# A change to a kernel

A Trainium2 kernel in Tile. Each change is traced through the code before it is run; then its result is given, and at the end why.

## The reference

~~~python
import numpy as np
def setup_inputs():
    m, k, n = 4096, 4096, 4096
    return {
        "a": np.random.randn(m, k).astype(np.float32),
        "b": np.random.randn(k, n).astype(np.float32),
        "bias": np.random.randn(n).astype(np.float32),
    }
def reference(a: np.ndarray, b: np.ndarray, bias: np.ndarray) -> np.ndarray:
    return np.tanh(np.matmul(a, b) + bias)
import numpy as _np_drawn
_drawn = setup_inputs
def setup_inputs():
    _np_drawn.random.seed(43460892)
    return _drawn()
~~~

## The kernel

This version passes the check below. Parts that the changes do not touch are left out, as marked.

~~~python
import heapq
from bisect import bisect_left, insort
from contextlib import ExitStack
import concourse.bass as bass
import concourse.tile as tile
from concourse import mybir
from concourse._compat import with_exitstack
from concourse.bass import ds
P = 128
QP = 32
NB = 512
NH = NB // 2
NCW = 2 * NB
T = 16
TB = 4
TP = T // 2
G = 2
WARM = 24
fp32 = mybir.dt.float32
fp16 = mybir.dt.float16
pair32 = mybir.dt.uint32
ADD = mybir.AluOpType.add
SUB = mybir.AluOpType.subtract
TANH = mybir.ActivationFunctionType.Tanh
PLACES = 51
UNITS = {"big": 4, "out": 2, "half": 1}
TWO = 1
KEPT = (('a11', 'a12'), ('s1', 'a22', 's4'), ('a11', 'a12', 's3', 's2', 's1', 'a22', 's4'), ())
NEAR = 11.0
REACH = 20.0
ORDER = ((2, 3, 4, 5, 6, 7), (7, 0, 4, 2, 6, 1, 3, 5), (2, 1, 4, 0, 3, 5, 6, 7), (7, 6, 5, 4, 3, 2, 1, 0))
LASTING = ((), (), (), ())
# ... lines 33 to 39 stand in the diff
KEEP_AT = (0, 1)
NAT_LEAD = 3.0
# ... lines 42 to 48 stand in the diff
RING = 8
DMA = {"POOL": (386000.0, 3.6), "LATER": (390000.0, 4.6), "in": (376000.0, 4.4), "out": (380000.0, 4.1), "open": (372000.0, 4.0)}
DMA2 = {"POOL": (386000.0, 3.8), "LATER": (390000.0, 4.6), "in": (376000.0, 4.4), "out": (388000.0, 3.7)}
FIRST_AT = 1.4
WARM_TIME = 7.6
# ... lines 54 to 71 stand in the diff
        self.atoms = range(atoms)
        self.writer, self.readers = {}, {}
        self.users = 0
        self.place = self.tile = None
        self.due = None
    def __getitem__(self, key):
        return self.tile[key]
class Place:
    def __init__(self, whole, at, units, over=None):
        self.whole, self.at, self.units, self.over = whole, at, units, over
        self.box = over.box if over and over.units < 4 else {}
        self.mate = None
class Places:
    def __init__(self, n):
        self.free = {4: [Place(i, 0, 4) for i in range(n)][::-1], 2: [Place(n, 0, 2)], 1: []}
    def room(self):
        return len(self.free[4]), len(self.free[2]), len(self.free[1])
    def take(self, units):
        if not self.free[units]:
            over = self.take(2 * units)
            a, b = (Place(over.whole, over.at + i * units, units, over) for i in range(2))
            a.mate, b.mate, b.box = b, a, a.box
            self.free[units].append(b)
            return a
        return self.free[units].pop()
    def give(self, place):
        line = self.free[place.units]
        if place.mate in line:
            line.remove(place.mate)
            self.give(place.over)
        else:
            line.append(place)
class Bank:
    def __init__(self, index):
        self.index = index
        self.atoms = range(2)
        self.writer, self.readers = {}, {}
        self.pe, self.rest = None, set()
        self.make = self.tile = None
    def __getitem__(self, key):
        if self.tile is None:
            self.tile = self.make(self.index)
        return self.tile[key]
class Op:
    __slots__ = (
        "parts", "n", "eng", "dur", "lag", "emit", "preds", "succs", "bufs", "nbytes", "hw", "soft", "early", "lead", "reach", "far",
        "unsent", "flying", "flow", "wait", "kind",
        "due", "left", "start", "done", "ready",
    )
class Plan:
    LATE = 0.18
    FAR = 50.0
    def __init__(self):
        self.ops = []
        self.bufs = []
        self.last_pe = None
        self.open = 0
    def buf(self, *args, **kw):
        buf = Buf(*args, **kw)
        self.bufs.append(buf)
        return buf
    def add(self, eng, dur, emit, reads=(), writes=(), nbytes=0, hw=True, soft=None, early=0.0, lead=0.0, reach=1e9, after=None):
        early, far = early if isinstance(early, tuple) else (early, self.FAR)
        op = Op()
        op.n, op.eng, op.dur, op.emit = len(self.ops), eng, dur, emit
        op.nbytes, op.hw, op.soft, op.early, op.lead = nbytes, hw, soft, early, lead
        op.parts = 4 if dur > 1 and not hw else 1
        op.reach, op.far = reach, far
        if nbytes:
            kind = "LATER" if not hw and early else ("open", "POOL")[self.open > 0] if not hw else "out" if soft is not None else "in"
            rate, op.wait = (DMA, DMA, DMA2)[self.open][kind]
            op.flow = nbytes / rate
            op.kind = 0 if soft is None else 2 if writes else 1
        op.lag = op.wait + op.flow if nbytes else self.LATE
        preds, seen = set(), {}
        for group, writing in ((reads, False), (writes, True)):
            for access in group:
                buf, atoms = access if isinstance(access, tuple) else (access, access.atoms)
                if isinstance(buf, Bank):
                    if eng == "PE":
                        preds |= buf.rest
                        buf.rest = set()
# ... lines 154 to 161 left out
                for i in atoms:
                    if i in buf.writer:
                        preds.add(buf.writer[i])
                    if writing:
                        preds.update(buf.readers.get(i, ()))
# ... lines 167 to 358 left out
):
# ... lines 360 to 418 left out
    stored, whole = set(), set()
# ... lines 420 to 452 left out
    def natural(pair, kept, own=False, spare=()):
# ... lines 454 to 456 left out
        if own:
            asum(s, "s3", "a11", "a21", SUB)
        asum(s, "s1", "a21", "a22", ADD)
        asum(s, "s2", "s1", "a11", SUB)
        if not own:
            asum(s, "s3", "a11", "a21", SUB, over="a21")
# ... lines 463 to 496 left out
    class Skew:
        low = None
        def __init__(self, name, duo, here=None, low=False):
# ... lines 500 to 510 left out
        def store(self, name, duo):
            move(name, duo, 0, self.y, 0, 2, True, soft=12.0)
            move(name, duo, 2, self.x, 0, 2, True, soft=12.0)
            skewed.add((name, duo))
# ... lines 515 to 520 left out
        keep(d.pairs[s], d.a[s], (name,), spare=(name,) if s else ())
    def sigma(name, duo, pq, soft=6.0):
# ... lines 523 to 526 left out
        move(name, duo, 0, v, 0, 1, True, soft=soft)
        skewed.add((name, duo))
    skewed, held_names, sixth = set(), {}, set()
    def fine_left(pq, name, duo=None, kept=False):
# ... lines 531 to 557 left out
        if kept and (name, duo) not in skewed:
            skewed.add((name, duo))
# ... lines 560 to 670 left out
    def fine(d, right, name, left, const, filler):
        left = fine_left(d.a, left, d.pairs[0] // 2, left in KEPT[d.c] and set(d.pairs) <= early)
# ... lines 673 to 682 left out
        if name == "P1":
# ... lines 684 to 710 left out
        if name != "P1":
# ... lines 712 to 714 left out
        if name != "P1":
            copy(at(sb[1], ALL, LO), at(al, ALL, HI), NH, ((al, (1,)),), ((sb[1], (0,)),))
        fine_product(to["y"][0], to["y"][2], left, right, "p3")
        if name != "P1":
            copy(at(sb[0], ALL, HI), at(be, ALL, LO), NH, ((be, (0,)),), ((sb[0], (1,)),))
            return sb
    def load_bias(c, after=None):
# ... lines 722 to 746 left out
    def work(duo, name, s, part=None, last=True):
        d, c, k, bop, pair = duo, duo.c, duo.k, duo.bop, duo.pairs[s]
        left, right, bank = {
            "P1": ("a11", "b11", D), "P2": ("a12", "b21", D), "P7": ("s3", "t3", I), "P6": ("s2", "t2", Z),
            "P5": ("s1", "t1", C), "P3": ("s4", "b22", C), "P4": ("a22", "t4", Z),
# ... lines 752 to 754 left out
        if name == "P3" and "s4" not in a_:
            asum(a_, "s4", "a12", "s2", SUB, over=None if d.stays else "s2")
            if "s4" in d.put:
                put_by(d, "s4", s)
                if s:
                    sigma("s4", pair // 2, d.a, 12.0)
        t0, nt = (0, T) if part is None or name == "P3" else (part * TP, TP)
        start = name == "P1" or (name == "P7" and part != 1)
        product(bank, a_[left], [bop.get((right, i)) for i in range(4)], t0, nt, start)
        b1 = k["b1"]
        if name == "P1":
            after_p1(d, s, part)
        elif name == "P7":
# ... lines 768 to 771 left out
        elif name == "P6":
            after_p6(d, s, part)
        elif name == "P5":
# ... lines 775 to 777 left out
        elif name == "P2":
# ... lines 779 to 784 left out
        elif name == "P3":
            finish(bank, 2 * pair, c * NCW + NB)
        elif name == "P4":
# ... lines 788 to 834 left out
    def run_duo(d, before):
# ... lines 836 to 840 left out
        def tail(*names):
            if d.last:
                for name, s in names:
                    work(d, name, s)
                for name, s in (("P3", 0), ("P4", 0), ("P3", 1), ("P4", 1)):
                    work(d, name, s)
                return None
            for name, s in (*names, ("P3", 0), ("P4", 0), ("P4", 1)):
                work(d, name, s)
            return lambda: work(d, "P3", 1)
        if d.parts:
# ... lines 852 to 855 left out
            both(d, "P1", "P7", "P6", "P2", "P5", "P4", part=0)
            d.u = [None] * 2
            both(d, "P1", "P7", "P6", "P2", "P5", part=1)
            work(d, "P3", 0, 1)
            work(d, "P4", 0, 1)
            work(d, "P4", 1, 1)
            return lambda: work(d, "P3", 1, 1)
        if d.x == 0:
            both(d, "P1")
            fill()
            both(d, "P7", "P6", "P5")
            return tail(("P2", 0), ("P2", 1))
        fine(d, d.right["P1"], "P1", "a11", edge(d.k, 0), fill)
        for s in range(2):
            after_p1(d, s, None)
        if d.x == 1:
            both(d, "P7", "P6", "P5")
            return tail(("P2", 0), ("P2", 1))
        if d.x == 2:
            d.p7 = fine(d, d.right["P7"], "P7", "s3", None, lambda: work(d, "P6", 0))
            lift(d, 0, None)
            work(d, "P6", 1)
            both(d, "P5")
            return tail(("P2", 0), ("P2", 1))
        d.p5 = [None] * 2
        d.p5 = fine(d, d.right["P5"], "P5", "s1", edge(d.k, 1), lambda: p6_early(d, 0))
        finish_p6(d, 0)
        work(d, "P2", 0)
        d.p7 = fine(d, d.right["P7"], "P7", "s3", None, lambda: work(d, "P6", 1))
        for s in range(2):
            lift(d, s, None)
        return tail(("P2", 1))
# ... lines 888 to 892 left out
        def __init__(self, pq, name, right, duo, kept, const=None):
# ... lines 894 to 909 left out
                tt(at(al, ALL, HI), at(be, ALL, LO), self.edge, ADD, NH, ((be, (0,)), *self.deps), ((al, (1,)),))
            else:
                copy(at(al, ALL, HI), at(be, ALL, LO), NH, ((be, (0,)),), ((al, (1,)),))
            copy(at(self.u), at(be, ALL, LO), NH, ((be, (0,)),), (self.u,))
        def third(self):
            al, be, u = self.al, self.be, self.u
            self.run(be, 0, "p7")
            tt(at(u), at(be, ALL, LO), at(u), SUB, NH, ((be, (0,)), u), (u,))
            self.run(al, 1, "p5")
            tt(at(be, ALL, HI), at(al, ALL, HI), at(u), ADD, NH, ((al, (1,)), u), ((be, (1,)),))
        def fourth(self, between):
            self.run(self.be, 0, "p4")
            between()
            self.run(self.al, 1, "p3")
    class Plain:
        def __init__(self, pq, name, right, pre=None, here=None):
            self.left, self.right, self.pre = [s[name] for s in pq], right, pre
            self.fresh = not pre and not here
            self.here = here or next_banks()
        def run(self, s, part):
            bank = self.here[s]
            if self.pre and not part:
                src, dep = self.pre(s)
                copy(at(bank), src, NB, dep, (bank,))
            left = self.left[s]
            buf, half = left.row(s)[part] if isinstance(left, Skew) else (left, part)
            product(bank, buf, self.right, part * TP, TP, self.fresh and not part, (half - part) * TP)
        def first(self):
            self.run(0, 0)
        def second(self):
            self.run(0, 1)
        def third(self):
            self.run(1, 0)
        def fourth(self, between):
            self.run(1, 1)
            between()
    ring, kept_banks = [3, 1, 0, 2], []
    def next_banks():
        i = next(i for i in ring if i not in kept_banks)
        ring.remove(i)
        ring.append(i)
        return banks[2 * i], banks[2 * i + 1]
    def finish_in(tl, s, row, col, box=None):
        box = box or (tl, (s,))
        act(NB, lambda: nc.scalar.activation(tl[ALL, s], tl[ALL, s], TANH), (box,), (box,), soft=2.0)
        add(
            "SP", 0.34,
            lambda: nc.sync.dma_start(out=out[ds(row * P, P), ds(col, NB)], in_=tl[ALL, s]),
            (box,), (), nbytes=P * NB * 4, soft=1.0,
        )
    def finish_sum(bank, part, s, row, col, box=None):
        box = box or (part, (s,))
        tt(at(part, ALL, s), at(bank), at(part, ALL, s), ADD, NB, (bank, box), (box,), soft=3.0)
        finish_in(part, s, row, col, box)
    def fetch_fine(pq, name, pairs, fine):
        duo = min(pairs) // 2
        if fine and (name, duo) in skewed:
            pq[0][name] = pq[1][name] = Skew(name, duo)
            return
        for s, p in zip(pq, pairs):
            s.update(fetch((name,), p))
    def uppers(c, i, pairs):
        if not set(pairs) <= stored:
            return [upper(p) for p in pairs]
        pq = [{}, {}]
        fetch_fine(pq, "a11", pairs, True)
        fetch_fine(pq, "a12", pairs, i < SECONDS[c])
        return pq
    def lowers(c, pairs, fine):
        duo = min(pairs) // 2
        if not set(pairs) <= whole:
            if all((name, duo) in skewed for name in BASIS):
                return all_skewed(c, duo, pairs, fine)
            return [others(c, p, fine) for p in pairs]
        pq = [{}, {}]
        if "s3" not in held_names[pairs[0]]:
            third(c, pq, pairs, fine)
        for product, name in (("P7", "s3"), ("P6", "s2"), ("P5", "s1"), ("P4", "a22"), ("P3", "s4")):
            if product == "P6" and duo in sixth or name in pq[0]:
                continue
# ... lines 990 to 996 stand in the diff
        have["s2"] = s2 = Skew("s2", duo, low="P6" not in fine and duo not in sixth)
        if "s3" not in held:
            have["s3"] = skew_sum("s3", have["a22"], s2, SUB)
        for name, x, op in (("s1", "a11", ADD), ("s4", "a12", SUB)):
            if name in held:
                have[name] = Skew(name, duo)
                continue
            x = Skew(x, duo)
            have[name] = skew_sum(name, *((s2, x) if op == ADD else (x, s2)), op, x)
        for name in LASTING[c]:
            have[name].store(name, duo)
        for p in pairs:
            held_names[p] = set(LASTING[c])
        return [have, have]
    def third(c, pq, pairs, fine):
        duo = min(pairs) // 2
        after = c + 1 < NC and RISE[c + 1][ORDER[c + 1][::-1].index(duo)] < 4
        if {"P7", "P4"} <= set(fine) and {("a22", duo), ("s2", duo)} <= skewed and not after:
            x = Skew("a22", duo)
            y = Skew("s2", duo)
            for u, v in ((x.y, y.y), (x.x, y.x)):
                tt(at(v), at(u), at(v), SUB, T * P, (u, v), (v,), wide=False)
            for s in pq:
                s["a22"], s["s3"] = x, y
            if "s3" in LASTING[c]:
                move("s3", duo, 0, y.y, 0, 2, True, soft=12.0)
                move("s3", duo, 2, y.x, 0, 2, True, soft=12.0)
                skewed.add(("s3", duo))
        else:
            for s, p in zip(pq, pairs):
                s.update(fetch(("a22", "s2"), p))
                asum(s, "s3", "a22", "s2", SUB, over="s2")
                if "s3" in LASTING[c]:
                    keep(p, s, ("s3",))
        for p in pairs if "s3" in LASTING[c] else ():
            held_names[p].add("s3")
    def upper(pair):
        if pair in stored:
            return fetch(("a11", "a12"), pair)
        s = {}
        for name in ("a11", "a12"):
            natural_tile(pair, name, s, SOFT)
        keep(pair, s, ("a11", "a12"))
        return s
    def others(c, pair, fine):
        if pair in whole:
            return fetch(("s3", "s2", "s1", "a22", "s4"), pair)
        if pair in stored:
            s = fetch(("a22", "s2", "a11", "a12"), pair)
            asum(s, "s3", "a22", "s2", SUB)
            asum(s, "s1", "s2", "a11", ADD, over="a11")
        else:
            s = fetch(("a11", "a12"), pair)
            for name in ("a21", "a22"):
                natural_tile(pair, name, s, SOFT)
            asum(s, "s1", "a21", "a22", ADD)
            asum(s, "s3", "a11", "a21", SUB, over="a21")
            asum(s, "s2", "s1", "a11", SUB, over="a11")
            keep(pair, s, ("a22", "s2"))
            stored.add(pair)
        asum(s, "s4", "a12", "s2", SUB, over="a12")
        if LASTING[c]:
            spare = [name for p, name in (("P7", "s3"), ("P5", "s1"), ("P3", "s4")) if p in fine and name in KEPT[c]]
            keep(pair, s, LASTING[c], spare=spare if pair % 2 else ())
            held_names[pair] = set(LASTING[c])
        return s
    waiting = []
    def step(one, after):
        one.first()
        if waiting:
            waiting.pop()(one.second)
        else:
            one.second()
        def rest(between, later=lambda: None):
            one.third()
            between()
            one.fourth(later)
            for s, bank in enumerate(one.here):
                after(s, bank)
        waiting.append(rest)
# ... lines 1077 to 1085 left out
    def pass_one(c, k, bop, rights, duos, held):
        later, last, on_chip = [], [], {}
        sixth.clear()
        sixth.update(min(p) // 2 for p in duos if THREE[c] and set(p) <= stored)
# ... lines 1090 to 1094 left out
        def six(i, pq, st, pairs, here):
# ... lines 1096 to 1105 left out
            if fine:
                one = Fine(pq, "s2", rights["P6"], duo, "s2" in KEPT[c])
# ... lines 1108 to 1117 left out
        def two(i, pq, st, pairs, here):
            if i < SECONDS[c]:
                step(
                    Fine(pq, "a12", rights["P2"], min(pairs) // 2, "a12" in KEPT[c]),
# ... lines 1122 to 1129 left out
        for i, pairs in enumerate(duos):
            pq = held if i == 0 and held else uppers(c, i, pairs)
            duo = min(pairs) // 2
            one = Fine(pq, "a11", rights["P1"], duo, "a11" in KEPT[c], ramp(k, 0))
# ... lines 1134 to 1157 left out
    def pass_two(c, k, bop, rights, duos, on_chip):
        def pre(tl):
            return lambda s: (at(tl, ALL, s), ((tl, (s,)),))
        def products(i, pairs):
            duo = min(pairs) // 2
            st = on_chip.get(duo)
# ... lines 1164 to 1183 left out
            def after_six(s, bank, st=st, fine=fine):
                if "P6" in fine:
# ... lines 1186 to 1193 left out
            def after_four(s, bank, st=st, pairs=pairs, fine=fine):
                if "P4" in fine:
# ... lines 1196 to 1207 left out
            def after_three(s, bank, cs=cs, pairs=pairs, fine=fine, in_cs=in_cs):
                if "P3" in fine:
# ... lines 1210 to 1212 left out
            for p in ("P7", "P6", "P5", "P4", "P3"):
                if p in fine and p not in rights:
                    name = {"P7": "t3", "P6": "t2", "P5": "t1", "P4": "t4", "P3": "b22"}[p]
                    rights[p] = fine_right(bop, name, LEFT.index(p) < 5 - min(RISE[c][i:]), (NEAR, FARTHER[c]))
            step(make("P7", pq, "s3", "t3"), after_seven)
            yield
            if duo not in sixth:
                step(make("P6", pq, "s2", "t2", start=pre(st)), after_six)
                yield
            step(make("P5", pq, "s1", "t1", ramp(k, 1), lambda s: (at(k["b1"], ALL, s), ((k["b1"], (s,)),))), after_five)
            yield
            step(make("P4", pq, "a22", "t4", start=pre(st)), after_four)
            yield
            one = make("P3", pq, "s4", "b22", start=lambda s, cs=cs, in_cs=in_cs: (at(cs, ALL, s), (in_cs(s),)))
            if ends and "P3" in fine:
# ... lines 1228 to 1244 left out
        def __init__(self, pq, name, right, duo, kept, const=None):
# ... lines 1246 to 1315 left out
    NEEDS = {"P1": (), "P2": ("U1",), "P6": ("U1",), "P7": ("U2",), "P4": ("U3",), "P5": ("U2", "U3"), "P3": ("V",)}
    MAKES = {"P1": "U1", "P6": "U2", "P7": "U3", "P5": "V"}
    LEFTS = {"P1": "a11", "P2": "a12", "P6": "s2", "P7": "s3", "P4": "a22", "P5": "s1", "P3": "s4"}
# ... lines 1319 to 1328 left out
    def hold_name(name, pairs):
        for p in pairs:
            held_names.setdefault(p, set()).add(name)
    def wide_left(name, pairs, lasts):
        pq, duo = [{}, {}], min(pairs) // 2
        if name == "s3" and duo in made_third:
            return made_third.pop(duo)
        if not set(pairs) <= stored:
# ... lines 1337 to 1341 left out
            for s, p in zip(pq, pairs):
# ... lines 1343 to 1345 left out
                asum(s, "s1", "a21", "a22", ADD)
                asum(s, "s3", "a11", "a21", SUB, over="a21")
                asum(s, "s2", "s1", "a11", SUB, over="a11")
                keep(p, s, ("a22", "s2", "s1", "s3"))
                stored.add(p)
            hold_name("s1", pairs)
            hold_name("s3", pairs)
            made_third[duo] = [{"s3": s["s3"]} for s in pq]
            return pq
        if name in BASIS or name in held_names.get(pairs[0], ()):
# ... lines 1356 to 1359 left out
        x, y, op, over = {"s3": ("a22", "s2", SUB, 1), "s1": ("s2", "a11", ADD, 1), "s4": ("a12", "s2", SUB, 0)}[name]
        lasts = lasts and name in WIDE_LASTING
        if {(x, duo), (y, duo)} <= skewed:
            u, v = (shared[duo][0]["s2"] if n == "s2" and duo in shared else Skew(n, duo) for n in (x, y))
            if name == "s1" and SHARED:
# ... lines 1365 to 1372 left out
        mine = shared.get(duo, pq)
# ... lines 1374 to 1383 left out
        if name == "s1" and SHARED:
# ... lines 1385 to 1388 left out
    def wide_pass(c, held):
# ... lines 1390 to 1411 left out
        def prepare(p):
            soon[0] = WIDE_EARLY[p]
            if p == "P1":
                load("b11")
                return split("b11", True)
            if p == "P2":
                load("b21")
                return split("b21", False)
            if p in ("P6", "P7"):
# ... lines 1421 to 1426 left out
                return split("t2", True) if p == "P6" else split("t3", False)
            if p == "P4":
# ... lines 1429 to 1432 left out
            if p == "P5":
# ... lines 1434 to 1438 left out
        order = [[2 * i, 2 * i + 1] for i in WIDE_ORDER]
# ... lines 1440 to 1459 left out
        for i, (p, pairs) in enumerate(seq):
# ... lines 1461 to 1470 left out
        def keep_value(i, v, pairs, tl, behind=None):
# ... lines 1472 to 1530 left out
        for i, (p, pairs) in enumerate(seq):
# ... lines 1532 to 1534 left out
            const = wide_ramp(0) if p == "P1" else wide_ramp(1) if p == "P5" else None
            have = {v: value(v, pairs) for v in NEEDS[p]}
            lasts = c + 2 < NC and (LEFTS[p] in BASIS or LEFTS[p] in WIDE_LASTING)
            pq = held if held and not i else wide_left(LEFTS[p], pairs, c + 2 < NC)
# ... lines 1539 to 1541 left out
            if p == "P1":
# ... lines 1543 to 1546 left out
            elif p in ("P6", "P7"):
# ... lines 1548 to 1552 left out
            else:
                v, r, j = {"P2": ("U1", 0, 0), "P4": ("U3", 1, 0), "P5": ("U3", 1, 1), "P3": ("V", 0, 1)}[p]
                o = have[v] if final[v] else two("o")
                if p == "P5":
                    made = have["U2"] if final["U2"] else two("v")
                def after(
                    s, h, bank, half=None, p=p, o=o, src=have[v], made=made, u2=have.get("U2"), done=done, behind=behind,
                    row=[2 * q + r for q in pairs], col=(c + j) * NCW, last=last,
                ):
                    sum_into(o, src, s, h, bank, half)
                    if p == "P5":
# ... lines 1564 to 1579 left out
    early = set(range(4, NP)) | set(FIRST)
# ... lines 1581 to 1649 left out
    def mms(todo):
        reads, writes, steps = {}, [], []
        for m, j, kt, start, stop in todo:
            h, t = divmod(kt, T)
            reads.setdefault(aq[m, h], set()).add(t // TB)
# ... lines 1655 to 1657 left out
            reads.setdefault(buf, set()).update(atoms)
# ... lines 1659 to 1748 left out
    for p in FIRST:
        s = {f"a{r + 1}{h + 1}": aq[2 * p + r, h] for r in range(2) for h in range(2)}
        asum(s, "s1", "a21", "a22", ADD, soft=2.0)
        asum(s, "s2", "s1", "a11", SUB, over="s1", soft=2.0)
# ... lines 1753 to 1759 left out
    stored |= early if TWO == 1 else set(range(NP))
    k, before, held = k0, None, None
    for c in range(NC):
        duos = [[2 * i, 2 * i + 1] for i in ORDER[c]]
        if c in (WIDE, WIDE + 1):
            if c == WIDE:
# ... lines 1766 to 1768 left out
                wide_pass(c, held)
                before = held = None
# ... lines 1771 to 1774 left out
                whole.update(p for p in range(NP) if held_names.get(p, set()) >= set(HELD))
            continue
        if c >= TWO:
# ... lines 1778 to 1784 left out
            rights["P1"] = fine_right(bop, "b11", True, NEAR)
            if SECONDS[c]:
                rights["P2"] = fine_right(bop, "b21", True, NEAR)
            if before:
                waiting.append(lambda between, before=before: (before(), between()))
            def rest():
                for blk in range(4):
                    for name in ("b12", "b22"):
                        raw_b(bop, c, name, blk, (NEAR, FARTHER[c]))
                    bsums(bop, blk, (NEAR, FARTHER[c]))
            if THREE[c]:
                rest()
                rights["P6"] = fine_right(bop, "t2", True, NEAR)
            on_chip = pass_one(c, k, bop, rights, duos, held)
# ... lines 1799 to 1801 left out
            before = held = None
            continue
        fines = {}
        for i, pairs in enumerate(duos):
# ... lines 1806 to 1809 left out
            d.x = STEEP[c][i]
# ... lines 1811 to 1814 left out
            if d.x and not d.parts:
                for name, r in (("P1", "b11"), ("P7", "t3"), ("P5", "t1"))[:d.x]:
# ... lines 1817 to 1819 left out
            d.put = AHEAD[i]
            for name in d.put:
                if name != "s4":
# ... lines 1823 to 1825 left out
            for p in d.pairs if d.put else ():
                held_names[p] = set(d.put)
                if d.put == HELD:
                    whole.add(p)
            before = run_duo(d, before)
            held = d.a
# ... lines 1832 to 1872 left out
~~~

## The check

Each version is built for the chip and then run in the instruction-level simulator with its race detector on. The run must end, and the outputs must be finite and agree with the reference within bounds. A version can fail by a data race, a semaphore race, a deadlock, NaN or inf, wrong values, a read of memory that it has not written, or a refusal by the build. The simulator fills memory that was never written with NaN and refuses most reads of bytes that still belong to an earlier tile. Tile gives a tile its slot at its first write; tiles of one tag take their slots in the order in which the code first writes them, while other ready work may be reordered; a deadlock over slots is found when the kernel is built. The race detector takes semaphore waits and drains, with what follows from them, as order. Queue order serves between TensorE's matmuls and transposes, except in the row-tile case below; on another engine it does not order a compute instruction's write after an earlier compute instruction's read, whatever the distance. It also counts as data races, when nothing orders them, two engines on one PSUM bank and 32-partition quadrant, reads included; two matmuls from different row tiles of one tiling mode into one bank and quadrant; and two Pool instructions in which different Q7 cores both read or both write the same 16 partitions, the cores being counted from each operand's start partition. A wait on an engine's compute instruction covers its earlier compute instructions. Most reads of SBUF or PSUM bytes last written under another tensor's name are refused, padding included.

## Change 1, to the kernel above

~~~diff
--- before.py
+++ after.py
@@ -33,7 +33,7 @@
 SHARED = True
 SOFT = 1.5
 BEHIND = 2
-FARTHER = (50, 65, 40, 45)
+FARTHER = (50, 65, 40, 60)
 THREE = (False, True, True, True)
 AFTER = (6, 6, 6, 6)
 HOLD = (1, 1, 1, 1)
@@ -42,7 +42,7 @@
 FIRST = (0, 1)
 WHOLE = ()
 SPARE = ("a11", "a12", "a22")
-AHEAD = ((), ("s1", "s3", "s4"), ("s1", "s3", "s4"), ("s1", "s3", "s4"), (), ())
+AHEAD = ((), (), (), (), (), ())
 HELD = ("s1", "s3", "s4")
 PLAIN = (0, 0, 0, 0)
 SMALL = 5
@@ -54,18 +54,18 @@
 SHARE = (0.31, 0.51, 0.43)
 RISE = ((), (4, 4, 4, 4, 4, 4, 4, 4), (4, 4, 4, 4, 4, 4, 4, 4), (4, 4, 4, 4, 4, 4, 4, 4))
 SECONDS = (0, 8, 8, 8)
-STEEP = ((0, 1, 1, 1, 1, 3), (), ())
+STEEP = ((0, 1, 2, 2, 2, 3), (), ())
 BASIS = ("a11", "a12", "a22", "s2")
 STORED = BASIS + ("s1", "s3", "s4")
 LEFT = ('P6', 'P7', 'P5', 'P4', 'P3')
 Q_ORDER = (0, 2, 1, 3)
 WIDE = 1
-WIDE_LASTING = ("s1", "s3", "s4")
+WIDE_LASTING = ("s3",)
 TOGETHER = (0, 0, 0, 0)
-WIDE_ORDER = (7, 6, 5, 4, 3, 2, 0, 1)
+WIDE_ORDER = (7, 6, 1, 5, 4, 3, 2, 0)
 WIDE_PASSES = ((("P1", 0),), (("P2", 0),), (("P6", 0), ("P7", 1)), (("P4", 0),), (("P5", 0), ("P3", 1)))
 TURN = 4
-WIDE_EARLY = {"P1": (11.0, 60), "P2": (11.0, 60), "P6": (11.0, 100), "P7": (11.0, 100), "P4": (11.0, 60), "P5": (11.0, 60), "P3": (11.0, 60)}
+WIDE_EARLY = {"P1": (11.0, 60), "P2": (11.0, 60), "P6": (11.0, 100), "P7": (11.0, 100), "P4": (11.0, 80), "P5": (11.0, 60), "P3": (11.0, 60)}
 class Buf:
     def __init__(self, name, shape, dtype=fp16, cls="big", atoms=1):
         self.name, self.shape, self.dtype, self.cls = name, shape, dtype, cls
@@ -990,7 +990,7 @@
             fetch_fine(pq, name, pairs, product in fine)
         return pq
     def all_skewed(c, duo, pairs, fine):
-        held = held_names.get(pairs[0], set())
+        held = [name for name in HELD if (name, duo) in skewed]
         have = {"a22": Skew("a22", duo)}
         if "s3" in held:
             have["s3"] = Skew("s3", duo)
~~~

### Trace

1. The hunks in order:
   - `FARTHER[3]` goes from 45 to 60. It feeds only the far half of `early` tuples for chunk 3's B loads and for the sums and differences formed from them (`bsums`, `fine_right`).
   - `AHEAD` becomes all empty. `d.put` is `()` in chunk 0, which affects DRAM stores of s1, s3, s4 and the sets `held_names`, `whole` and `skewed`.
   - `STEEP[0]` goes from (0,1,1,1,1,3) to (0,1,2,2,2,3). Duos 4, 5 and 6 take the fine P7 path, with its PSUM banks and the fine right side of t3.
   - `WIDE_LASTING` shrinks to `("s3",)`.
   - `WIDE_ORDER` moves duo 1 from last to third.
   - `WIDE_EARLY["P4"]` far goes from 60 to 80.
   - `all_skewed` takes `held` from `skewed` instead of `held_names`.

2. `FARTHER` and `WIDE_EARLY`. In `add`, `early, far = early if isinstance(early, tuple) else (early, self.FAR)` puts the value in `op.far`. It governs how far ahead a load may be planned. Dependencies come from `buf.writer` and `buf.readers` and do not use it. Could an earlier load take a place that an older operation needs? The planner's placement lines are left out. `Places` has 51 whole places and one half place. P1 to P3 of the wide pass already use 60 and P6/P7 use 100, so 80 lies within the range that this planner is given. No ordering is lost.

3. `AHEAD`, first trip: i=0, duo 2, was already `()`. Middle trip: i=2, duo 4. `for name in d.put` makes no trip, and `for p in d.pairs if d.put else ()` makes none. So `held_names` and `whole` gain nothing. Last trip: i=5, duo 7, was already `()`.
   Is s4 still formed for chunk 0's own P3? In `work`, `if name == "P3" and "s4" not in a_:` calls `asum(a_, "s4", "a12", "s2", SUB, ...)`, and `if "s4" in d.put` is false. The operand exists on chip and only its stores disappear. The in-place form with `over="s2"` depends on `d.stays`, whose setting is left out. P6 precedes P3 in every printed branch, so s2 has been used by then.

4. Who used the missing stores? `wide_left` asks `name in BASIS or name in held_names.get(pairs[0], ())`. For s1 on duo 4 this is now false, so the line `x, y, op, over = {...}[name]` derives it from s2 and a11. a11 has had its P1 trip and s2 its P6 trip in earlier wide passes. Both names are in `BASIS`, and `lasts` is true since `c + 2 < NC` is 3 < 4 (4096/1024 = 4 chunks). For s3 at P7, a22 may not be skewed yet, because P4 comes later. If it is not, the test `{(x, duo), (y, duo)} <= skewed` fails and the natural route is taken (`mine = shared.get(duo, pq)`). Its details are left out, but duos 2, 6 and 7 came to the same test before, having had empty `AHEAD` entries. For s4, a12 comes from P2 and s2 from P6, and both precede P3.

5. `STEEP` 2, duos 4 to 6. In `run_duo`, `d.x` = 2 first runs the fine P1 and `after_p1` for both s. Then comes `d.p7 = fine(d, d.right["P7"], "P7", "s3", None, lambda: work(d, "P6", 0))`. Is `d.right["P7"]` made? `for name, r in (("P1","b11"),("P7","t3"),("P5","t1"))[:d.x]` covers P1 and P7 for x=2. P5 goes through `both(d, "P5")` and reads `bop.get(("t1", i))`, as it does for x=1.
   Is P6(0) lifted twice or never? It runs as filler while `d.p7` is not yet assigned, and `lift(d, 0, None)` follows. P6(1) runs after the assignment with no explicit lift, so `after_p6` has to lift it. In the x=1 branch P7 precedes P6 with no explicit lift either, so `after_p6` must lift when P7's value exists. In x=3 P6(1) is a filler with an explicit lift after it. The two halves of x=2 match one known case each. The body of `after_p6` is left out.

6. Does the fine P7 spoil s3 or what it was formed from? `fine_left(d.a, left, ..., left in KEPT[d.c] and ...)` gets False, since `KEPT[0]` is ("a11","a12"). No skewed s3 is recorded in chunk 0. Later work in this branch uses s2, s1, a12, a22 and s4. s4 comes from a12 and s2, not from s3. In the plan, PSUM use between TensorE and another engine is ordered through `Bank.pe` and `Bank.rest`, which act on a whole bank, so such a pair on one bank gets a dependency.

7. `WIDE_ORDER`. `FIRST` covers pairs 0 and 1, and `early = set(range(4, NP)) | set(FIRST)`, so only duo 1 is unstored. (7,6,1,5,4,3,2,0) has every duo once. The first is still 7, matching `held = d.a` from chunk 0's last duo.
   With P7 lagging by one, the third wide pass reads P6(7), P6(6), P7(7), P6(1), P7(6), P6(5), P7(1), and so on. At P6(1) the unstored branch forms s1, s3 and s2, does `keep(p, s, ("a22", "s2", "s1", "s3"))`, adds the pairs to `stored`, and sets `made_third[duo]`. P7(1) then does `return made_third.pop(duo)`. Only P6(5) and P7(6) lie between, so s3 stays resident briefly. At the end the sequence is P6(0), P7(2), P7(0), all on stored duos. By P4, P5 and P3 duo 1 is stored, so those fetches have earlier writers in program order.

8. `WIDE_LASTING` and chunk 3. For duo 4, `held_names` holds at most {s3}. `held_names.get(p, set()) >= set(HELD)` is false, so `whole` stays empty. For duo 1 it holds {s1, s3}, without s4. So `lowers(3, ...)` goes past `if not set(pairs) <= whole`, and with all four of BASIS skewed it calls `all_skewed`. This route is new for all eight duos.

9. Inside `all_skewed`, duo 4: `held` is ["s3"] if the wide pass stored it skewed. `have["s3"] = Skew("s3", duo)` then reads a record that its own key vouches for. s1 is `skew_sum("s1", s2, x, ADD, x)` with x = a11, and s4 is a12 − s2. Both match the plain formulas `asum(s, "s1", "s2", "a11", ADD)` and `asum(s, "s4", "a12", "s2", SUB)`.
   Duo 1: `held_names` includes s1, stored by `keep` in natural form, while `lasts` for s1 is now false. A `Skew("s1", 1)` read would find no skewed record. The changed line tests `(name, duo) in skewed`, so s1 is recomputed. That closes the suspicion.

10. Is s2 complete there? `low="P6" not in fine and duo not in sixth`. `THREE[3]` is True and every pair is stored, so `sixth` holds every duo and `low` is False. P6 is skipped in `pass_two` by `if duo not in sixth`, as pass one does it. `LASTING[3]` is empty, so nothing is stored after the sums. `held_names[p] = set()` has no later reader, chunk 3 being the last.

11. Space. A pair's half is 16·128·2 = 4,096 bytes per partition, one whole place. Five names for two pairs make about ten places of 51, if a Skew is that size. The full sum cannot be formed from printed lines. A planner stall is the remaining risk in this step.

12. Weighing: names, stores and readers agree throughout, and the `held` line fits the smaller lasting set. The riskiest new access is the skewed read in `all_skewed`, closed by `if (name, duo) in skewed`. What stays open is the unseen `skew_sum`, `after_p6` and placement. The forecast is a pass, with a slot deadlock or wrong values as the lesser possibilities.

Verdict before the run: it passes the check (chance of passing: 76 in 100).

### Result

The version passed the check.

## Why change 1 passed

A near version produced NaN or inf:

~~~text
NonfiniteError: s1_1_79 has 131072 nan elements, 50%
~~~

From that version to this one:

~~~diff
--- before.py
+++ after.py
@@ -991,5 +991,5 @@
         return pq
     def all_skewed(c, duo, pairs, fine):
-        held = held_names.get(pairs[0], set())
+        held = [name for name in HELD if (name, duo) in skewed]
         have = {"a22": Skew("a22", duo)}
         if "s3" in held:
~~~

In the wide pass duo 1 (pairs 2 and 3) is the only duo not yet in `stored`. Its branch runs `keep(p, s, ("a22", "s2", "s1", "s3"))` pair by pair, then `hold_name("s1", pairs)`. So `held_names` says that s1 exists, but not in which form. With every `AHEAD` entry empty and `WIDE_LASTING = ("s3",)` s4 is never held, `whole` stays empty, and chunk 3 goes through `all_skewed`.

There the near version took `held_names.get(pairs[0], set())` and built `Skew("s1", 1)`, a read in the skewed layout that `skewed` does not record. The message fits: `s1_1_79` has 131072 NaN elements, half of 262144 = 128·2048, one buffer of T·P columns. Likely half the bytes read had been stored and half never; the store layout is left out.

`held = [name for name in HELD if (name, duo) in skewed]` drops s1 for duo 1, and `skew_sum` forms it from s2 and a11. In the earlier kernel all three sums lasted, which likely put every pair in `whole`; that route reads through `fetch_fine`, which itself tests `(name, duo) in skewed`. The deciding rule comes from the code: a Skew may be read only where `skewed` records it. NaN for unwritten memory is the check's rule.

On a chip. No chip run of this version is shown, and a pass in the simulator leaves that open.

The trace in hindsight. Step 9 decided it: it names duo 1, the natural `keep`, the missing skewed s1 and the changed line that closes it. Step 8 gave the route, with `held_names` {s1, s3} for duo 1. Step 2 is right that P1, P2 and P3 of the wide pass already use 60 and P6 and P7 use 100; P5 has 60 as well. Steps 5, 10 and 11 rested on left-out lines: the body of `after_p6`, the running of P6 in pass one, and the placement. The pass settles these doubts for this build and simulator run: no slot deadlock, P6 lifted properly, `skew_sum` right within bounds.

To carry over. When a change sends data down another read path, check that the test guarding the read records the layout stored, not merely that the name was stored once; try it on the one group filled by a different branch.
